# Two transformer layers with feed-forwards, gated dual attention and stick-breaking attention

A Trainium2 kernel in Tile, and a series of changes to it. Each change is traced through the code, then its result is given.

The kernel keeps the activations transposed in eight `x[k]` tiles and runs four feed-forwards, a gated two-branch attention and a stick-breaking attention over them. Weights follow one fixed list, `plan`: `load_ahead` brings chunks into four `wraw` slots on the SP queue, `split_ahead` turns each into a high and a low part in three `wh` and three `wl` slots, and `weight` hands them out in order, checked by an assert. `MANUAL` keeps PE, Activation and SP in written order, while the Vector engine and GpSimd may be reordered; the framework adds the semaphores and gives out slots. `Flow` interleaves a generator of dense matmuls with the attention steps, and its `due` list runs delayed callbacks as `t` advances. PSUM is eight one-bank tiles under one tag, and most temporaries share the 70 slots of tag `sl`.

## The inputs

The reference program's inputs, by name, type and shape:

~~~text
x: float32 [1, 512, 1024]
n1_g: float32 [1, 1024]
ffn1_w_in: float32 [1, 1024, 5632]
ffn1_w_out: float32 [1, 2816, 1024]
n2_g: float32 [1, 1024]
w_in: float32 [1, 1024, 4936]
rel_bias: float32 [1, 8, 257]
w_branch_a: float32 [1, 512, 1024]
w_branch_b: float32 [1, 512, 1024]
w_out: float32 [1, 1024, 1024]
n3_g: float32 [1, 1024]
ffn2_w_in: float32 [1, 1024, 5632]
ffn2_w_out: float32 [1, 2816, 1024]
nf_g: float32 [1024]
l0_ff1_norm_2: float32 [1024]
l0_ff1_w_in_2: float32 [1024, 5632]
l0_ff1_w_out_2: float32 [2816, 1024]
l0_mix_norm_2: float32 [1024]
l0_sb_w_qkv_2: float32 [1024, 3072]
l0_sb_q_norm_2: float32 [64]
l0_sb_k_norm_2: float32 [64]
l0_sb_w_o_2: float32 [1024, 1024]
l0_ff2_norm_2: float32 [1024]
l0_ff2_w_in_2: float32 [1024, 5632]
l0_ff2_w_out_2: float32 [2816, 1024]
l1_ff1_norm_2: float32 [1024]
l1_ff1_w_in_2: float32 [1024, 5632]
l1_ff1_w_out_2: float32 [2816, 1024]
l1_mix_norm_2: float32 [1024]
l1_lru_w_in_2: float32 [1024, 2048]
l1_lru_conv_w_2: float32 [4, 1024]
l1_lru_conv_b_2: float32 [1024]
l1_lru_w_r_2: float32 [16, 64, 64]
l1_lru_b_r_2: float32 [1024]
l1_lru_w_i_2: float32 [16, 64, 64]
l1_lru_b_i_2: float32 [1024]
l1_lru_lambda_2: float32 [1024]
l1_lru_w_o_2: float32 [1024, 1024]
l1_ff2_norm_2: float32 [1024]
l1_ff2_w_in_2: float32 [1024, 5632]
l1_ff2_w_out_2: float32 [2816, 1024]
~~~

## The kernel

This version passes the check below.

~~~python
from contextlib import ExitStack
import numpy as np
import concourse.bass as bass
import concourse.tile as tile
from concourse import mybir
from concourse._compat import with_exitstack
F32 = mybir.dt.float32
F32R = mybir.dt.float32r
AF = mybir.ActivationFunctionType
OP = mybir.AluOpType
PSUM = bass.MemoryType.PSUM
P = 128
S = 512
D = 1024
KD = 8
DFF = 2816
NF = 22
EPS = 1e-6
NEG = -1e30
TAKEN = -3e38
T_QI, T_KI, T_QA, T_KA, T_QB, T_KB, T_GA, T_GB = 0, 4, 5, 9, 13, 17, 18, 26
N_T = 34
VCOLS = 648
VH = 324
G_N1, G_N2, G_N3, G_NF, G_F1, G_MX, G_F2 = range(7)
class Flow:
    def __init__(self):
        self.t = 0
        self.due = []
        self.dense = None
    def at(self, delay, fn):
        self.due.append((self.t + delay, fn))
    def fire(self):
        while True:
            now = [d for d in self.due if d[0] <= self.t]
            if not now:
                return
            self.due = [d for d in self.due if d[0] > self.t]
            for _, fn in now:
                fn()
    def pull(self, n):
        for _ in range(n):
            got = 0 if self.dense is None else next(self.dense, 0)
            self.t += 1
            self.fire()
            if got == 0:
                self.dense = None
            if got != 1:
                return False
        return True
    def settle(self):
        while self.due:
            self.t += 1
            self.fire()
@with_exitstack
def block_kernel(ctx: ExitStack, tc: tile.TileContext, a, out):
    nc = tc.nc
    dve, act, pe, pool = nc.vector, nc.scalar, nc.tensor, nc.gpsimd
    consts = ctx.enter_context(tc.tile_pool(name="consts", bufs=1))
    wpool = ctx.enter_context(tc.tile_pool(name="wpool", bufs=3))
    slots = ctx.enter_context(tc.tile_pool(name="slots", bufs=NSLOT))
    small = ctx.enter_context(tc.tile_pool(name="small", bufs=8))
    psum = ctx.enter_context(tc.tile_pool(name="psum", bufs=8, space=PSUM))
    if MANUAL is not None:
        ctx.enter_context(tc.manual_schedule(**MANUAL))
    def sl(dt=F32):
        return slots.tile([P, S], dt, name="sl", tag="sl")
    def bank():
        return psum.tile([P, S], F32, name="ps", tag="ps")
    plan = []
    for n in range(2 * NF):
        plan.append((a["f1_in"][n], 1024))
    def out_chunks(w):
        for m in range(KD):
            for k0, nk in ((0, 8), (8, 8), (16, 6)):
                plan.append((w[m][:, k0 * P:(k0 + nk) * P], nk * P))
    def v_chunks(w, half):
        for c0, nk in ((0, 3), (3, 3), (6, 2)):
            plan.append((w[half][:, c0 * VH:(c0 + nk) * VH], nk * VH))
    def sv_chunks(half):
        for c in range(4):
            plan.append((a["sb_v"][half][:, c * 1024:(c + 1) * 1024], 1024))
    out_chunks(a["f1_out"])
    v_chunks(a["mix_v"], 0)
    for n in MIX_HEAD:
        plan.append((a["mix_t"][n], 1024))
    v_chunks(a["mix_v"], 1)
    for n in MIX_BODY:
        plan.append((a["mix_t"][n], 1024))
    for m in range(KD):
        plan.append((a["br"][m][:, :512], 512))
    for m in range(KD):
        plan.append((a["br"][m][:, 512:], 512))
    for m in range(KD):
        plan.append((a["w_out"][m], 1024))
    for n in range(2 * NF):
        plan.append((a["f2_in"][n], 1024))
    out_chunks(a["f2_out"])
    for n in range(2 * NF):
        plan.append((a["f3_in"][n], 1024))
    out_chunks(a["f3_out"])
    for kind, n in SB_ORDER:
        if kind == "v":
            sv_chunks(n)
        else:
            plan.append((a["sb_qk"][n], 1024))
            plan.append((a["sb_qk"][8 + n], 1024))
    for m in range(KD):
        plan.append((a["sb_o"][m], 1024))
    for n in range(2 * NF):
        plan.append((a["f4_in"][n], 1024))
    out_chunks(a["f4_out"])
    raws, ready, taken = [], [], [0]
    def load_ahead(most=SPLIT_AHEAD + RAW_BUFS):
        while len(raws) < len(plan) and len(raws) < taken[0] + most:
            src, n = plan[len(raws)]
            raw = wpool.tile([P, 1024], F32, name="wraw", tag="wraw", bufs=RAW_BUFS)
            nc.sync.dma_start(raw[:, :n], src)
            raws.append(raw)
    def split_ahead(most=SPLIT_AHEAD):
        while len(ready) < len(plan) and len(ready) < taken[0] + most:
            c = len(ready)
            raw, n = raws[c], plan[c][1]
            wh = wpool.tile([P, 1024], F32R, name="wh", tag="wh", bufs=SPLIT_AHEAD + 1)
            wl = wpool.tile([P, 1024], F32R, name="wl", tag="wl", bufs=SPLIT_AHEAD + 1)
            act.activation(wh[:, :n], raw[:, :n], AF.Copy)
            dve.tensor_tensor(wl[:, :n], raw[:, :n], wh[:, :n].bitcast(F32), op=OP.subtract)
            ready.append((wh, wl))
            raws[c] = None
            load_ahead()
    def weight(src, n):
        c = taken[0]
        assert str(plan[c][0]) == str(src) and plan[c][1] == n, (c, plan[c], src)
        got = ready[c]
        ready[c] = None
        taken[0] = c + 1
        load_ahead()
        return got
    def split(x):
        h = sl(F32R)
        l = sl(F32R)
        act.activation(h, x, AF.Copy)
        dve.tensor_tensor(l, x, h.bitcast(F32), op=OP.subtract)
        return h, l
    def mm3(ps, wh, wl, xh, xl, start, stop):
        pe.matmul(ps, wh, xh, start=start, stop=False)
        pe.matmul(ps, wh, xl, start=False, stop=False)
        pe.matmul(ps, wl, xh, start=False, stop=stop)
    x = [consts.tile([P, S], F32, name=f"x{k}") for k in range(KD)]
    gains = consts.tile([P, 58], F32, name="gains")
    nc.scalar.dma_start(gains, a["gains"])
    load_ahead(1)
    for k in range(KD):
        nc.sync.dma_start(x[k], a["x"][k])
    load_ahead()
    cmat = consts.tile([P, 4 * P], F32, name="cmat")
    nc.scalar.dma_start(cmat, a["cmat"])
    ones = cmat[:, 0:P]
    ident = cmat[:, P:2 * P]
    later = cmat[:, 2 * P:3 * P]
    halves = cmat[:, 3 * P:4 * P]
    act.preload_act_table_set("natural_log_exp_and_others")
    def gain(n, k):
        return gains[:, n * 8 + k:n * 8 + k + 1]
    epst = consts.tile([P, 1], F32, name="epst")
    dve.memset(epst, EPS)
    def rsqrt(out_t, ps, scale):
        y = sl()
        act.activation(y, ps, AF.Ln, scale=scale, bias=epst)
        act.activation(y, y, AF.Exp, scale=-0.5)
        t = sl()
        dve.scalar_tensor_tensor(t, y, -0.5 * scale, y, op0=OP.mult, op1=OP.mult)
        dve.scalar_tensor_tensor(t, ps, EPS / scale, t, op0=OP.add, op1=OP.mult)
        dve.scalar_tensor_tensor(out_t, t, 1.5, y, op0=OP.add, op1=OP.mult)
    class Norm:
        def __init__(self):
            self.acc = None
        def add(self, t, scale=1.0):
            if self.acc is None:
                self.acc = sl()
                act.activation(self.acc, t, AF.Square, scale=scale)
            else:
                sq = sl()
                act.activation(sq, t, AF.Square, scale=scale)
                dve.tensor_tensor(self.acc, self.acc, sq, op=OP.add)
        def total(self):
            ps = bank()
            pe.matmul(ps, ones, self.acc, start=True, stop=True)
            return ps
        def rstd(self):
            ps = self.total()
            act.preload_act_table_set("natural_log_exp_and_others")
            r = sl()
            rsqrt(r, ps, 1.0 / D)
            return r
    def scaled_split(t, g):
        h = sl(F32R)
        l = sl(F32R)
        act.activation(h, t, AF.Copy, scale=g)
        dve.scalar_tensor_tensor(l, t, g, h.bitcast(F32), op0=OP.mult, op1=OP.subtract)
        return h, l
    def proj(ps, src, n, xs, k0=0, total=KD):
        wh, wl = weight(src, n)
        nk = n // P
        for k in range(nk):
            c = slice(k * P, (k + 1) * P)
            mm3(ps, wh[:, c], wl[:, c], xs[k0 + k][0], xs[k0 + k][1], k0 + k == 0, k0 + k == total - 1)
            if k == nk - 1:
                split_ahead()
            yield 1
    def run(g):
        for _ in g:
            pass
    def ffn(xs, rstd, w_in, w_out, done, lag=2):
        hid = []
        rs = None
        wait = []
        def finish(pg, pu):
            g = sl()
            dve.tensor_tensor(g, pg, rs, op=OP.mult)
            act.activation(g, g, AF.Silu)
            dve.tensor_tensor(g, pu, g, op=OP.mult)
            hid.append(split(g))
        for f in range(NF):
            pg, pu = bank(), bank()
            run(proj(pg, w_in[2 * f], 1024, xs))
            run(proj(pu, w_in[2 * f + 1], 1024, xs))
            wait.append((pg, pu))
            if f == 0:
                rs = rstd()
            if f + 1 >= lag:
                for w in wait:
                    finish(*w)
                wait = []
        for m in range(KD):
            ps = bank()
            for k0, nk in ((0, 8), (8, 8), (16, 6)):
                run(proj(ps, w_out[m][:, k0 * P:(k0 + nk) * P], nk * P, hid, k0, NF))
            t = sl()
            dve.scalar_tensor_tensor(t, ps, 0.5, rs, op0=OP.mult, op1=OP.mult)
            dve.tensor_tensor(x[m], x[m], t, op=OP.add)
            done(m)
    norm = Norm()
    xs = []
    split_ahead(1)
    for k in range(KD):
        xs.append(scaled_split(x[k], gain(G_N1, k)))
    split_ahead()
    for k in range(KD):
        norm.add(x[k])
    later_r = consts.tile([P, P], F32R, name="later_r")
    dve.tensor_copy(later_r, later)
    ones_r = consts.tile([P, P], F32R, name="ones_r")
    dve.tensor_copy(ones_r, ones)
    cc = consts.tile([P, KD], F32, name="cc")
    dve.tensor_tensor(cc, gains[:, G_NF * 8:G_NF * 8 + 8], gains[:, G_F1 * 8:G_F1 * 8 + 8], op=OP.mult)
    qg = consts.tile([P, 1], F32, name="qg")
    dve.tensor_scalar(qg, gains[:, 56:57], 0.125, None, op0=OP.mult)
    adm = consts.tile([P, P], F32, name="adm")
    pool.memset(adm, 0.0)
    pool.memset(adm[0:64, 64:128], NEG)
    nrm2 = Norm()
    hs = []
    def done1(m):
        nrm2.add(x[m])
        hs.append(scaled_split(x[m], gain(G_N2, m)))
    ffn(xs, norm.rstd, a["f1_in"], a["f1_out"], done1)
    F = Flow()
    cs = [sl(), sl()]
    nc.scalar.dma_start(cs[0], a["rope"][0])
    nc.scalar.dma_start(cs[1], a["rope"][1])
    turned = [sl(), sl()]
    for t in turned:
        pool.memset(t, 0.0)
    def column_of(r, out_c):
        pt = bank()
        for b in range(4):
            pe.transpose(pt[:, b * P:(b + 1) * P], r[:, b * P:(b + 1) * P], ident)
        for b in range(4):
            dve.tensor_copy(out_c[:, b:b + 1], pt[:, b * P:b * P + 1])
    rcol = consts.tile([P, 4], F32, name="rcol")
    state = {}
    T = {}
    def evac(ps, scale=1.0):
        t = sl()
        if scale == 1.0:
            dve.tensor_tensor(t, ps, state["r"], op=OP.mult)
        else:
            dve.scalar_tensor_tensor(t, ps, scale, state["r"], op0=OP.mult, op1=OP.mult)
        return t
    def rope(t, n):
        r = turned[0]
        turned.reverse()
        for b in (0, 64):
            nc.scalar.dma_start(r[b:b + 8, :], t[b + 8:b + 16, :])
            nc.scalar.dma_start(r[b + 8:b + 16, :], t[b:b + 8, :])
        def finish():
            u = sl()
            dve.tensor_tensor(u, r, cs[1], op=OP.mult)
            dve.tensor_tensor(t, t, cs[0], op=OP.mult)
            dve.tensor_tensor(t, t, u, op=OP.add)
            T[n] = t
        F.at(5, finish)
    def t_tile(n):
        ps = bank()
        yield from proj(ps, a["mix_t"][n], 1024, hs)
        def finish():
            scale = 0.125 if n < T_KI or T_QA <= n < T_KA or T_QB <= n < T_KB else 1.0
            t = evac(ps, scale)
            if n <= T_KI or T_QB <= n <= T_KB:
                F.at(2, lambda: rope(t, n))
            else:
                T[n] = t
        F.at(1, finish)
    vab = [sl() for _ in range(4)]
    vb = consts.tile([P, 4, 136], F32, name="vb")
    wsc = consts.tile([P, 4, 8], F32, name="wsc")
    def v_tile(half):
        pv = [bank() for _ in range(4)]
        for c0, nk in ((0, 3), (3, 3), (6, 2)):
            wh, wl = weight(a["mix_v"][half][:, c0 * VH:(c0 + nk) * VH], nk * VH)
            for b in range(4):
                for k in range(nk):
                    kk = c0 + k
                    hh, hl = hs[kk][0][:, b * P:(b + 1) * P], hs[kk][1][:, b * P:(b + 1) * P]
                    c = slice(k * VH, (k + 1) * VH)
                    pe.matmul(pv[b][:, :VH], hh, wh[:, c], start=kk == 0, stop=False)
                    pe.matmul(pv[b][:, :VH], hh, wl[:, c], start=False, stop=False)
                    pe.matmul(pv[b][:, :VH], hl, wh[:, c], start=False, stop=kk == KD - 1)
                if b == 3:
                    split_ahead()
                yield 1
        def finish():
            for b in range(4):
                r = rcol[:, b:b + 1]
                if half == 0:
                    dve.tensor_scalar(vb[:, b, :], pv[b][:, :136], r, None, op0=OP.mult)
                    dve.tensor_scalar(vab[b][:, :VH - 136], pv[b][:, 136:VH], r, None, op0=OP.mult)
                else:
                    dve.tensor_scalar(vab[b][:, VH - 136:], pv[b][:, :VH], r, None, op0=OP.mult)
            if half == 0:
                dve.tensor_scalar(wsc, vb[:, :, 128:136], 8.0 ** -0.5, None, op0=OP.mult)
        if half == 0:
            state["r"] = nrm2.rstd()
            F.at(6, lambda: column_of(state["r"], rcol))
            F.at(7, finish)
        else:
            F.at(1, finish)
    def head_dense():
        yield from v_tile(0)
        for n in MIX_HEAD:
            yield from t_tile(n)
    ga = {}
    oa, ob = [None] * 4, [None] * 4
    def body_dense():
        yield from v_tile(1)
        for n in MIX_BODY:
            yield from t_tile(n)
        for m in range(KD):
            ps = bank()
            yield from proj(ps, a["br"][m][:, :512], 512, oa, 0, 4)
            def finish(ps=ps, m=m):
                t = sl()
                act.copy(t, ps)
                ga[m] = t
            F.at(1, finish)
    bmask = [adm, None, None, None]
    def scores():
        rl = {}
        items = [(i, h) for i in (3, 2, 1) for h in range(8)]
        def add(i, h, t):
            n = (i + 1) * P
            dve.scalar_tensor_tensor(bmask[i][:, :n], t[:, :n], wsc[:, i, h:h + 1], bmask[i][:, :n],
                                     op0=OP.mult, op1=OP.add)
        prev = None
        for i, h in items:
            n = (i + 1) * P
            if h == 0:
                bmask[i] = sl()
                pool.memset(bmask[i][:, :n], 0.0)
                pool.memset(bmask[i][0:64, n - 64:n], NEG)
            hr = slice((h % 2) * 64, (h % 2) * 64 + 64)
            ps = bank()
            pe.matmul(ps[:, :n], T[T_QI + h // 2][hr, i * P:(i + 1) * P], T[T_KI][hr, :n], start=True, stop=True)
            t = sl()
            act.activation(t[:, :n], ps[:, :n], AF.Relu)
            if prev is not None:
                add(*prev)
            prev = (i, h, t)
            yield 1
        add(*prev)
        yield 1
    def topk():
        for i in (3, 2, 1):
            n = (i + 1) * P
            sc = bmask[i]
            for _ in range(16):
                m8 = small.tile([P, 8], F32, name="m8")
                dve.max(m8, sc[:, :n])
                yield 1
                dve.match_replace(sc[:, :n], m8, sc[:, :n], TAKEN)
                yield 1
            dve.tensor_scalar(sc[:, :n], sc[:, :n], 0.5 * TAKEN, NEG, op0=OP.is_gt, op1=OP.mult)
            yield 1
    def attention(heads, per_step):
        items = [(h, i) for h in range(len(heads)) for i in range(4)]
        live = {}
        pts = {}
        def front(h, i):
            q, kt, hr, v_of, add_of, emit = heads[h]
            n = (i + 1) * P
            ps = bank()
            pe.matmul(ps[:, :n], q()[hr, i * P:(i + 1) * P], kt()[hr, :n], start=True, stop=True)
            s = sl()
            mx = small.tile([P, 1], F32, name="mx")
            sm = small.tile([P, 1], F32, name="sm")
            dve.tensor_tensor_reduce(s[:, :n], ps[:, :n], add_of(i), -1.0, 3e38, OP.add, OP.min, mx)
            act.activation(s[:, :n], s[:, :n], AF.Exp, bias=mx, scale=-1.0, accum_out=sm)
            live[h, i] = (s, sm)
        def norm_(h, i):
            s, sm = live[h, i]
            n = (i + 1) * P
            dve.reciprocal(sm, sm)
            act.activation(s[:, :n], s[:, :n], AF.Copy, scale=sm)
        def turn(h, i):
            s, _ = live.pop((h, i))
            pt = bank()
            for j in range(i + 1):
                pe.transpose(pt[:, j * P:(j + 1) * P], s[:, j * P:(j + 1) * P], ident)
            if i == 0:
                pts[h] = slots.tile([P, S], F32, name="sl", tag="sl"), sl(), sl(), sl()
            for j in range(i + 1):
                act.copy(pts[h][j][:, i * P:(i + 1) * P], pt[:, j * P:(j + 1) * P])
        def back(h):
            q, kt, hr, v_of, add_of, emit = heads[h]
            po = bank()
            pt = pts.pop(h)
            for j in range(4):
                pe.matmul(po[:, j * P:], v_of(j), pt[j][:, j * P:], start=j == 0, stop=j == 3)
            emit(po, hr)
        for t in range(len(items) + 3):
            if t < len(items):
                front(*items[t])
            if 2 <= t < len(items) + 2:
                turn(*items[t - 2])
            if t >= 3 and items[t - 3][1] == 3:
                back(items[t - 3][0])
            for _ in range(per_step):
                next(tk, 0)
            yield 1
            if t < len(items):
                norm_(*items[t])
    def emitter(store, n):
        box = {}
        def emit(po, hr):
            if "o" not in box:
                box["o"] = sl()
                act.copy(box["o"][hr, :], po[hr, :])
            else:
                act.copy(box["o"][hr, :], po[hr, :])
                store[n] = split(box["o"])
        return emit
    bias = {}
    def bias_of(h):
        bias[h] = sl()
        nc.gpsimd.dma_start(bias[h], a["bias"][h])
        pool.memset(bias[h][0:64, S - 64:S], NEG)
    heads_a, heads_b = [], []
    for n in range(4):
        ea, eb = emitter(oa, n), emitter(ob, n)
        for g in range(2):
            h = 2 * n + g
            hr = slice(g * 64, g * 64 + 64)
            def add_a(i, h=h):
                if i == 0 and h + 2 < 8:
                    bias_of(h + 2)
                return bias[h][:, S - (i + 1) * P:]
            heads_a.append((lambda n=n: T[T_QA + n], lambda n=n: T[T_KA + n], hr,
                            lambda j, n=n: vab[j][:, n * P:(n + 1) * P], add_a, ea))
            heads_b.append((lambda n=n: T[T_QB + n], lambda: T[T_KB], hr, lambda j: vb[:, j, 0:128],
                            lambda i: bmask[i][:, :(i + 1) * P], eb))
    F.dense = head_dense()
    while F.pull(1):
        pass
    F.dense = body_dense()
    F.pull(3)
    bias_of(0)
    bias_of(1)
    credit = 0.0
    def weave(side, rate):
        nonlocal credit
        for _ in side:
            credit += rate
            k = int(credit)
            credit -= k
            F.pull(k)
    weave(scores(), RATE_SC)
    while T_KA not in T:
        F.pull(1)
    F.pull(2)
    tk = topk()
    weave(attention(heads_a + heads_b, 3), RATE_AB)
    while F.pull(1):
        pass
    F.settle()
    mg = []
    def gates(m):
        if m < KD:
            for t in (T[T_GB + m], T[T_GA + m]):
                act.activation(t, t, AF.Sigmoid)
    gates(0)
    gates(1)
    for m in range(KD):
        pb = bank()
        run(proj(pb, a["br"][m][:, 512:], 512, ob, 0, 4))
        gates(m + 2)
        sa, sb = T.pop(T_GA + m), T.pop(T_GB + m)
        pool.tensor_tensor(sa, ga[m], sa, op=OP.mult)
        dve.tensor_tensor(sb, pb, sb, op=OP.mult)
        dve.tensor_tensor(sa, sa, sb, op=OP.add)
        mg.append(split(sa))
    norm = Norm()
    xs = []
    for m in range(KD):
        ps = bank()
        run(proj(ps, a["w_out"][m], 1024, mg))
        dve.tensor_tensor(x[m], ps, x[m], op=OP.add)
        norm.add(x[m])
        xs.append(scaled_split(x[m], gain(G_N3, m)))
    nf, nf1 = Norm(), Norm()
    ys = []
    def done2(m):
        nf.add(x[m])
        nf1.add(x[m], gain(G_NF, m))
        ys.append(scaled_split(x[m], cc[:, m:m + 1]))
    ffn(xs, norm.rstd, a["f2_in"], a["f2_out"], done2)
    def rstd_pair():
        r = nf.rstd()
        ps = nf1.total()
        m1 = sl()
        dve.tensor_tensor(m1, ps, r, op=OP.mult)
        dve.tensor_tensor(m1, m1, r, op=OP.mult)
        r2 = sl()
        rsqrt(r2, m1, 1.0 / D)
        dve.tensor_tensor(r2, r2, r, op=OP.mult)
        state["nf"] = r
        return r2
    nx = Norm()
    zs = []
    def done3(m):
        nx.add(x[m])
        zs.append(scaled_split(x[m], gain(G_MX, m)))
    def ffn3_norm():
        r2 = rstd_pair()
        for m in range(KD):
            dve.scalar_tensor_tensor(x[m], x[m], gain(G_NF, m), state["nf"], op0=OP.mult, op1=OP.mult)
        return r2
    ffn(ys, ffn3_norm, a["f3_in"], a["f3_out"], done3)
    F = Flow()
    v = [[None, None] for _ in range(4)]
    rcol2 = consts.tile([P, 4], F32, name="rcol2")
    Q, K = {}, {}
    def sv_tile(half):
        pv = [bank() for _ in range(4)]
        for c in range(4):
            wh, wl = weight(a["sb_v"][half][:, c * 1024:(c + 1) * 1024], 1024)
            for b in range(4):
                for k in range(2):
                    kk = c * 2 + k
                    hh, hl = zs[kk][0][:, b * P:(b + 1) * P], zs[kk][1][:, b * P:(b + 1) * P]
                    cl = slice(k * S, (k + 1) * S)
                    pe.matmul(pv[b], hh, wh[:, cl], start=kk == 0, stop=False)
                    pe.matmul(pv[b], hh, wl[:, cl], start=False, stop=False)
                    pe.matmul(pv[b], hl, wh[:, cl], start=False, stop=kk == KD - 1)
                    if b == 3 and k == 1:
                        split_ahead()
                    yield 1
        def finish():
            for b in range(4):
                v[b][half] = sl()
                dve.tensor_scalar(v[b][half], pv[b], rcol2[:, b:b + 1], None, op0=OP.mult)
        F.at(1, finish)
    def qk_tile(n, which, g):
        ps = bank()
        yield from proj(ps, a["sb_qk"][n], 1024, zs)
        if "r2" not in state:
            state["r2"] = nx.rstd()
            F.at(7, lambda: column_of(state["r2"], rcol2))
        def first():
            t = sl()
            dve.tensor_tensor(t, ps, state["r2"], op=OP.mult)
            sq = sl()
            act.activation(sq, t, AF.Square)
            F.at(3, lambda: second(t, sq))
        def second(t, sq):
            pm = bank()
            pe.matmul(pm, halves, sq, start=True, stop=True)
            rs = sl()
            rsqrt(rs, pm, 1.0 / 64)
            dve.scalar_tensor_tensor(t, t, g, rs, op0=OP.mult, op1=OP.mult)
            which[n % 8] = t
        F.at(1, first)
    def sb_dense():
        for kind, n in SB_ORDER:
            if kind == "v":
                yield from sv_tile(n)
            else:
                yield from qk_tile(n, Q, qg)
                yield from qk_tile(8 + n, K, gains[:, 57:58])
        for m in range(EARLY):
            early.append((bank(), weight(a["sb_o"][m], 1024)))
            if m == 0:
                split_ahead()
            for k in range(7):
                while os_[k] is None:
                    yield 2
                ps, (wh, wl) = early[m]
                c = slice(k * P, (k + 1) * P)
                mm3(ps, wh[:, c], wl[:, c], *os_[k], k == 0, False)
                yield 1
    early = []
    COLS = {0: (0, 0), 1: (1, 0), 3: (1, 384), 2: (2, 0)}
    os_ = [None] * KD
    def stick():
        live = {}
        o = {}
        def front(h):
            q, k = Q[h // 2], K[h // 2]
            hr = slice((h % 2) * 64, (h % 2) * 64 + 64)
            pz = [bank() for _ in range(3)]
            for sb in (0, 1, 3, 2):
                b, c = COLS[sb]
                w = S - sb * P
                pe.matmul(pz[b][:, c:c + w], k[hr, sb * P:(sb + 1) * P], q[hr, sb * P:], start=True, stop=True)
            return pz
        def soft(pz):
            lb, sh, slo = [], [], []
            ls = []
            for b in range(3):
                w = 256 if b == 2 else S
                l = sl()
                act.activation(l[:, :w], pz[b][:, :w], AF.Abs)
                act.activation(l[:, :w], l[:, :w], AF.Exp, scale=-1.0)
                act.activation(l[:, :w], l[:, :w], AF.Ln, bias=1.0)
                t = sl()
                dve.scalar_tensor_tensor(t[:, :w], pz[b][:, :w], 0.0, l[:, :w], op0=OP.min, op1=OP.subtract)
                lb.append(t)
                dve.scalar_tensor_tensor(l[:, :w], pz[b][:, :w], 0.0, l[:, :w], op0=OP.max, op1=OP.add)
                for sb in range(4):
                    if COLS[sb][0] == b:
                        d = l[:, COLS[sb][1]:COLS[sb][1] + P]
                        pool.affine_select(d, d, pattern=[[1, P]], compare_op=OP.is_gt, fill=0.0,
                                           base=0, channel_multiplier=-1)
                ls.append(l)
            for b in range(3):
                w = (S, 384, 256)[b]
                hh, ll = sl(F32R), sl(F32R)
                act.activation(hh[:, :w], ls[b][:, :w], AF.Copy)
                dve.tensor_tensor(ll[:, :w], ls[b][:, :w], hh[:, :w].bitcast(F32), op=OP.subtract)
                sh.append(hh)
                slo.append(ll)
            return lb, ls, sh, slo
        def middle(sp, sh, slo):
            pc = [bank() for _ in range(3)]
            for sb in (0, 1, 3, 2):
                b, c = COLS[sb]
                for j in range(sb, 4):
                    bj, cj = COLS[j]
                    w = S - j * P
                    dst = pc[b][:, c + (j - sb) * P:c + (j - sb) * P + w]
                    if w == P:
                        pe.matmul(dst, later if j == sb else ones, sp[bj][:, cj:cj + w], start=j == sb, stop=True)
                        continue
                    m = later_r if j == sb else ones_r
                    for part in (sh, slo):
                        pe.matmul(dst, m, part[bj][:, cj:cj + w], start=j == sb and part is sh, stop=False)
            return pc
        def weights(lb, pc):
            for b in range(3):
                w = 256 if b == 2 else S
                dve.tensor_tensor(lb[b][:, :w], lb[b][:, :w], pc[b][:, :w], op=OP.subtract)
                act.activation(lb[b][:, :w], lb[b][:, :w], AF.Exp)
                for sb in range(4):
                    if COLS[sb][0] == b:
                        d = lb[b][:, COLS[sb][1]:COLS[sb][1] + P]
                        pool.affine_select(d, d, pattern=[[1, P]], compare_op=OP.is_gt, fill=0.0,
                                           base=0, channel_multiplier=-1)
        def back(h, lb):
            n = h // 2
            hr = slice((h % 2) * 64, (h % 2) * 64 + 64)
            po = bank()
            for sb in range(4):
                b, c = COLS[sb]
                w = S - sb * P
                pe.matmul(po[:, sb * P:], v[sb][n // 4][:, (n % 4) * P:(n % 4 + 1) * P], lb[b][:, c:c + w],
                          start=sb == 0, stop=sb == 3)
            if h % 2 == 0:
                o[n] = sl()
            act.copy(o[n][hr, :], po[hr, :])
            if h % 2:
                os_[n] = split(o.pop(n))
        H = 16
        for t in range(H + 2):
            if t < H:
                while min(t // 2 + 1, 7) not in K and F.pull(1):
                    pass
                while t // 2 not in K:
                    F.t += 1
                    F.fire()
                pz = front(t)
                live[t] = soft(pz)
            yield 1
            if 1 <= t <= H:
                lb, ls, sh, slo = live[t - 1]
                pc = middle(ls, sh, slo)
                weights(lb, pc)
                live[t - 1] = lb
            yield 1
            if t >= 2:
                while v[0][(t - 2) // 8] is None and F.pull(1):
                    pass
                back(t - 2, live.pop(t - 2))
            yield 1
    F.dense = sb_dense()
    while 0 not in K:
        F.pull(1)
    credit = 0.0
    weave(stick(), RATE_SB)
    while F.pull(1):
        pass
    F.settle()
    norm = Norm()
    xs = []
    for m in range(KD):
        if m < EARLY:
            ps, (wh, wl) = early[m]
            c = slice(7 * P, 8 * P)
            mm3(ps, wh[:, c], wl[:, c], *os_[7], False, True)
            split_ahead()
        else:
            ps = bank()
            run(proj(ps, a["sb_o"][m], 1024, os_))
        dve.tensor_tensor(x[m], ps, x[m], op=OP.add)
        norm.add(x[m])
        xs.append(scaled_split(x[m], gain(G_F2, m)))
    def done4(m):
        nc.sync.dma_start(out[m], x[m])
    ffn(xs, norm.rstd, a["f4_in"], a["f4_out"], done4)
NSLOT = 70
RAW_BUFS = 4
SPLIT_AHEAD = 2
MANUAL = dict(engines={mybir.EngineType.PE, mybir.EngineType.Activation, mybir.EngineType.SP})
RATE_SC = 1.4
RATE_AB = 3.6
RATE_SB = 2.7
EARLY = 3
MIX_HEAD = [T_KI, 0, 1, 2, 3]
MIX_BODY = [T_QA, T_KA, T_QA + 1, T_KA + 1, T_QA + 2, T_KA + 2, T_QA + 3, T_KA + 3, T_QB, T_QB + 1, T_QB + 2,
            T_QB + 3, T_KB] + list(range(T_GA, T_GA + 16))
SB_ORDER = [("q", 0), ("v", 0), ("q", 1), ("q", 2), ("q", 3), ("q", 4), ("q", 5), ("v", 1), ("q", 6), ("q", 7)]
def _tiles(w, order=None):
    kk, n = w.shape
    t = w.reshape(kk // P, P, n // P, P).transpose(2, 1, 0, 3).reshape(n // P, P, kk)
    return np.ascontiguousarray(t if order is None else t[order])
def _cols(w, half):
    n = w.shape[1]
    return np.ascontiguousarray(w.reshape(KD, P, n // half, half).transpose(2, 1, 0, 3).reshape(n // half, P, KD * half))
def _rope_consts():
    inv = np.power(np.float32(500000.0), -np.arange(0, 16, 2, dtype=np.float32) / np.float32(16))
    ang = np.arange(S, dtype=np.float32)[None, :] * inv.astype(np.float32)[:, None]
    c = np.ones((P, S), np.float32)
    s = np.zeros((P, S), np.float32)
    for b in (0, 64):
        c[b:b + 16] = np.concatenate([np.cos(ang)] * 2)
        s[b:b + 16] = np.concatenate([-np.sin(ang), np.sin(ang)])
    return np.stack([c, s]).astype(np.float32)
def _const_mats():
    i = np.arange(P)
    ones = np.ones((P, P), np.float32)
    ident = np.eye(P, dtype=np.float32)
    later = (i[:, None] > i[None, :]).astype(np.float32)
    halves = (i[:, None] // 64 == i[None, :] // 64).astype(np.float32)
    return np.concatenate([ones, ident, later, halves], axis=1)
def _layout(inp):
    g = lambda n: np.asarray(inp[n])
    r = {}
    r["x"] = np.ascontiguousarray(g("x")[0].T.reshape(KD, P, S))
    cols = [g("n1_g")[0], g("n2_g")[0], g("n3_g")[0], g("nf_g"), g("l0_ff1_norm_2"), g("l0_mix_norm_2"),
            g("l0_ff2_norm_2")]
    cols = [c.reshape(KD, P).T for c in cols]
    cols += [np.concatenate([g(n)] * 2)[:, None] for n in ("l0_sb_q_norm_2", "l0_sb_k_norm_2")]
    r["gains"] = np.ascontiguousarray(np.concatenate(cols, axis=1))
    r["cmat"] = _const_mats()
    r["rope"] = _rope_consts()
    pair = np.stack([np.arange(NF), NF + np.arange(NF)], axis=1).ravel()
    for n, wi, wo in (("f1", g("ffn1_w_in")[0], g("ffn1_w_out")[0]), ("f2", g("ffn2_w_in")[0], g("ffn2_w_out")[0]),
                      ("f3", g("l0_ff1_w_in_2"), g("l0_ff1_w_out_2")), ("f4", g("l0_ff2_w_in_2"), g("l0_ff2_w_out_2"))):
        r[n + "_in"] = _tiles(wi, pair)
        r[n + "_out"] = _tiles(wo)
    w = g("w_in")[0]
    ofs = np.cumsum([0, 512, 512, 512, 512, 128, 128, 512, 64, 8, 1024, 1024])
    qa, ka, va, qb, kb, vb, qi, ki, wi, ga, gb = (np.arange(ofs[i], ofs[i + 1]) for i in range(11))
    perm = np.concatenate([np.concatenate([np.arange(h * 64, h * 64 + 64), np.arange((h + 4) * 64, (h + 5) * 64)])
                           for h in range(4)])
    r["mix_t"] = _tiles(w[:, np.concatenate([qi, ki, ki, qa, ka, qb[perm], kb, ga, gb])])
    r["mix_v"] = _cols(w[:, np.concatenate([vb, wi, va])], VH)
    q = np.arange(P)[:, None]
    c = np.arange(S)[None, :]
    r["bias"] = np.ascontiguousarray(g("rel_bias")[0][:, np.clip(384 + q - c, -128, 128) + 128])
    br = [_tiles(g("w_branch_a")[0]), _tiles(g("w_branch_b")[0][perm])]
    r["br"] = np.ascontiguousarray(np.concatenate(br, axis=2))
    r["w_out"] = _tiles(g("w_out")[0])
    wq = g("l0_sb_w_qkv_2")
    r["sb_qk"] = _tiles(wq[:, :2048])
    r["sb_v"] = _cols(wq[:, 2048:], S)
    r["sb_o"] = _tiles(g("l0_sb_w_o_2"))
    return r
def kernel(**inputs):
    import concourse.bacc as bacc
    from concourse.bass_utils import run_bass_kernel_spmd as run
    arrays = _layout(inputs)
    nc = bacc.Bacc("TRN2", target_bir_lowering=False, num_devices=1)
    aps = {n: nc.dram_tensor(f"in_{n}_dram", v.shape, mybir.dt.from_np(v.dtype), kind="ExternalInput").ap()
           for n, v in arrays.items()}
    out = nc.dram_tensor("out_0_dram", (KD, P, S), F32, kind="ExternalOutput").ap()
    with tile.TileContext(nc) as tc:
        block_kernel(tc, aps, out)
    r = run(nc, [{f"in_{n}_dram": v for n, v in arrays.items()}], core_ids=[0])
    o = r.results[0]["out_0_dram"].reshape(D, S)
    return np.ascontiguousarray(o.T).reshape(1, S, D)
~~~

## The check

Each version is built for the chip and then run in the instruction-level simulator with its race detector on. The run must end, and the outputs must be finite and agree with the reference within bounds. A version can fail by a data race (a PSUM bank conflict among them), a semaphore race, a deadlock, NaN or inf, wrong values, a read of memory that it has not written, or a refusal by the build. The simulator fills memory that was never written with NaN and refuses most reads of bytes that still belong to an earlier tile. Tile gives a tile its slot at its first write; tiles of one tag take their slots in the order in which the code first writes them, while other ready work may be reordered; a deadlock over slots is found when the kernel is built.

## Change 1, to the kernel above

~~~diff
--- before.py
+++ after.py
@@ -149,10 +149,11 @@
     x = [consts.tile([P, S], F32, name=f"x{k}") for k in range(KD)]
     gains = consts.tile([P, 58], F32, name="gains")
     nc.scalar.dma_start(gains, a["gains"])
-    load_ahead(1)
+    raw0 = None
     for k in range(KD):
-        nc.sync.dma_start(x[k], a["x"][k])
-    load_ahead()
+        (nc.scalar if k % 2 else nc.sync).dma_start(x[k], a["x"][k])
+        if k == 1:
+            load_ahead()
     cmat = consts.tile([P, 4 * P], F32, name="cmat")
     nc.scalar.dma_start(cmat, a["cmat"])
     ones = cmat[:, 0:P]
~~~

The loads of `x[k]` now alternate between the `nc.sync` and `nc.scalar` queues, and one full `load_ahead()` follows `x[1]`, replacing `load_ahead(1)` before the loop and `load_ahead()` after it. Two things are to be checked: whether every `wraw` slot that `load_ahead()` waits for is released by work not needing a later `x[k]`, and whether every `x[k]` has landed before `scaled_split` reads it.

`load_ahead()` runs with `taken[0]` at 0, so it writes six loads, `raws[0]` to `raws[5]`, against `RAW_BUFS = 4`. On SP the order is `x[0]`, the six raws, then `x[2]`, `x[4]`, `x[6]`, and `MANUAL` keeps SP and Activation in written order. On Activation, `split_ahead(1)` copies `raws[0]`; then come the eight copies of `scaled_split(x[k], gain(G_N1, k))`; only the `split_ahead()` after that loop copies `raws[1]`. The first split needs no `x[k]`, so `raws[0]` is freed and `raws[4]` takes its slot. The four slots now belong to `raws[1]` to `raws[4]`, and `raws[5]` waits for `raws[1]`.

Each `scaled_split` waits for the load of its `x[k]`, so no stale value is read. That wait closes the circle. `raws[5]` needs the copy of `raws[1]`; that copy stands behind the copy of `x[2]` on Activation; the copy of `x[2]` needs its load; and that load stands behind `raws[5]` on SP. No `wraw` slot is released again, and the build ends in a deadlock.

Verdict: it deadlocks.

Result: the version deadlocked.

~~~text
DeadlockException: Deadlock detected!
Tile wraw_94 (needed by I-95, InstDMACopy from kernel.py::118) is waiting for a slot of tag 'wraw' (without tag= or offset=, a tile's tag is its name) of pool 'wpool' (bufs=4); all of that tag's slots are held by wraw_86, wraw_88, wraw_90, wraw_92.
If the tiles on a line above must be live at the same time, raise bufs= for their tag or give some of them another tag.
  line 827, in kernel: with tile.TileContext(nc) as tc:
~~~

## Change 2, to the kernel above

This one passes the check and is taken as given; a later change starts from it.

~~~diff
--- before.py
+++ after.py
@@ -40,13 +40,11 @@
                 fn()
     def pull(self, n):
         for _ in range(n):
-            got = 0 if self.dense is None else next(self.dense, 0)
+            if self.dense is None or next(self.dense, 0) == 0:
+                self.dense = None
+                return False
             self.t += 1
             self.fire()
-            if got == 0:
-                self.dense = None
-            if got != 1:
-                return False
         return True
     def settle(self):
         while self.due:
~~~

## Change 3, on top of change 2

~~~diff
--- before.py
+++ after.py
@@ -109,14 +109,14 @@
         plan.append((a["f4_in"][n], 1024))
     out_chunks(a["f4_out"])
     raws, ready, taken = [], [], [0]
-    def load_ahead(most=SPLIT_AHEAD + RAW_BUFS):
-        while len(raws) < len(plan) and len(raws) < taken[0] + most:
+    def load_ahead():
+        while len(raws) < len(plan) and len(raws) < taken[0] + SPLIT_AHEAD + RAW_BUFS:
             src, n = plan[len(raws)]
             raw = wpool.tile([P, 1024], F32, name="wraw", tag="wraw", bufs=RAW_BUFS)
             nc.sync.dma_start(raw[:, :n], src)
             raws.append(raw)
-    def split_ahead(most=SPLIT_AHEAD):
-        while len(ready) < len(plan) and len(ready) < taken[0] + most:
+    def split_ahead():
+        while len(ready) < len(plan) and len(ready) < taken[0] + SPLIT_AHEAD:
             c = len(ready)
             raw, n = raws[c], plan[c][1]
             wh = wpool.tile([P, 1024], F32R, name="wh", tag="wh", bufs=SPLIT_AHEAD + 1)
@@ -147,10 +147,11 @@
     x = [consts.tile([P, S], F32, name=f"x{k}") for k in range(KD)]
     gains = consts.tile([P, 58], F32, name="gains")
     nc.scalar.dma_start(gains, a["gains"])
-    load_ahead(1)
+    raw0 = None
     for k in range(KD):
-        nc.sync.dma_start(x[k], a["x"][k])
-    load_ahead()
+        (nc.scalar if k % 2 else nc.sync).dma_start(x[k], a["x"][k])
+        if k == 1:
+            load_ahead()
     cmat = consts.tile([P, 4 * P], F32, name="cmat")
     nc.scalar.dma_start(cmat, a["cmat"])
     ones = cmat[:, 0:P]
@@ -240,12 +241,14 @@
             done(m)
     norm = Norm()
     xs = []
-    split_ahead(1)
     for k in range(KD):
         xs.append(scaled_split(x[k], gain(G_N1, k)))
-    split_ahead()
-    for k in range(KD):
-        norm.add(x[k])
+        if k < 2:
+            split_ahead()
+    def rstd1():
+        for k in range(KD):
+            norm.add(x[k])
+        return norm.rstd()
     later_r = consts.tile([P, P], F32R, name="later_r")
     dve.tensor_copy(later_r, later)
     ones_r = consts.tile([P, P], F32R, name="ones_r")
@@ -262,7 +265,7 @@
     def done1(m):
         nrm2.add(x[m])
         hs.append(scaled_split(x[m], gain(G_N2, m)))
-    ffn(xs, norm.rstd, a["f1_in"], a["f1_out"], done1)
+    ffn(xs, rstd1, a["f1_in"], a["f1_out"], done1, lag=3)
     F = Flow()
     cs = [sl(), sl()]
     nc.scalar.dma_start(cs[0], a["rope"][0])
@@ -605,18 +608,6 @@
             else:
                 yield from qk_tile(n, Q, qg)
                 yield from qk_tile(8 + n, K, gains[:, 57:58])
-        for m in range(EARLY):
-            early.append((bank(), weight(a["sb_o"][m], 1024)))
-            if m == 0:
-                split_ahead()
-            for k in range(7):
-                while os_[k] is None:
-                    yield 2
-                ps, (wh, wl) = early[m]
-                c = slice(k * P, (k + 1) * P)
-                mm3(ps, wh[:, c], wl[:, c], *os_[k], k == 0, False)
-                yield 1
-    early = []
     COLS = {0: (0, 0), 1: (1, 0), 3: (1, 384), 2: (2, 0)}
     os_ = [None] * KD
     def stick():
@@ -730,14 +721,8 @@
     norm = Norm()
     xs = []
     for m in range(KD):
-        if m < EARLY:
-            ps, (wh, wl) = early[m]
-            c = slice(7 * P, 8 * P)
-            mm3(ps, wh[:, c], wl[:, c], *os_[7], False, True)
-            split_ahead()
-        else:
-            ps = bank()
-            run(proj(ps, a["sb_o"][m], 1024, os_))
+        ps = bank()
+        run(proj(ps, a["sb_o"][m], 1024, os_))
         dve.tensor_tensor(x[m], ps, x[m], op=OP.add)
         norm.add(x[m])
         xs.append(scaled_split(x[m], gain(G_F2, m)))
@@ -751,7 +736,6 @@
 RATE_SC = 1.4
 RATE_AB = 3.6
 RATE_SB = 2.7
-EARLY = 3
 MIX_HEAD = [T_KI, 0, 1, 2, 3]
 MIX_BODY = [T_QA, T_KA, T_QA + 1, T_KA + 1, T_QA + 2, T_KA + 2, T_QA + 3, T_KA + 3, T_QB, T_QB + 1, T_QB + 2,
             T_QB + 3, T_KB] + list(range(T_GA, T_GA + 16))
~~~

Startup loads of `x` use two queues around one `load_ahead()`, first splits and norm sums move, the first `ffn` uses `lag=3`, and the early `sb_o` path goes. Two things are to be checked: whether the `wraw` slots `load_ahead()` needs are freed without waiting for `x[2]` or later, and whether the open `pg`/`pu` banks plus the bank of `rstd1` fit in `psum`.

`load_ahead()` after `x[1]` writes six loads on SP, behind `x[0]` and ahead of `x[2]`. With four slots, `raws[4]` and `raws[5]` need `raws[0]` and `raws[1]` freed. `split_ahead()` at `k` 0 splits both, because `SPLIT_AHEAD = 2`, and three `wh` and `wl` slots hold the two pairs. On Activation the only `x[k]` copy ahead of them is that of `x[0]`, whose load leads the raws. Both slots come free without `x[2]`.

With `lag=3` the open banks are two for `f` 0, one for `total()` in `rstd1`, and two each for `f` 1 and 2: 7 of 8 before the first `finish`. The next `pg` takes the eighth. The `pu` after it waits for a bank to be released: that of `total()` once `rsqrt` has read it, or the first `pg` once `finish` has read it, which needs `rs`; the work for `rs` stands earlier on PE and Activation.

With the early path gone, `proj` takes `sb_o` in `plan` order, 0 to 7. `sb_dense` now ends with `K[7]` still due, and at `t` 14 the loop `while t // 2 not in K:` raises `F.t` until it is set.

Verdict: it passes the check.

Result: the version passed the check.

## Change 4, to the kernel above

~~~diff
--- before.py
+++ after.py
@@ -732,14 +732,8 @@
     norm = Norm()
     xs = []
     for m in range(KD):
-        if m < EARLY:
-            ps, (wh, wl) = early[m]
-            c = slice(7 * P, 8 * P)
-            mm3(ps, wh[:, c], wl[:, c], *os_[7], False, True)
-            split_ahead()
-        else:
-            ps = bank()
-            run(proj(ps, a["sb_o"][m], 1024, os_))
+        ps = bank()
+        run(proj(ps, a["sb_o"][m], 1024, os_))
         dve.tensor_tensor(x[m], ps, x[m], op=OP.add)
         norm.add(x[m])
         xs.append(scaled_split(x[m], gain(G_F2, m)))
~~~

The last `sb_o` loop now runs a fresh `bank()` and a full `proj` for every `m`, while `sb_dense` still fills `early` for the first `EARLY` values. Two things are to be checked: whether `plan[taken[0]]` is the chunk of `a["sb_o"][m]` at each `weight` call, and whether `ready` holds a split pair at that index.

`plan` holds 292 chunks before `a["sb_o"]`: 68 for each of the first three feed-forwards, 64 for the mixing layer with its projections, and 24 for `sb_qk` and `sb_v`. `sb_dense` still calls `weight(a["sb_o"][m], 1024)` for `m` 0, 1 and 2, and it is exhausted by the end of the `while F.pull(1)` after `stick`, since every `os_` it waits for is set by then. `taken[0]` is therefore 295, and `plan[295]` is `a["sb_o"][3]`. The last loop starts at `m` 0, and its `proj` asks `weight` for `a["sb_o"][0]`. The strings differ, so `assert str(plan[c][0]) == str(src) and plan[c][1] == n` fails.

`ready` has a second fault at that index. The last `qk_tile` leaves it 294 long, and the `split_ahead()` at `m` 0 makes it 295. `m` 1 and 2 split nothing, so `ready[295]` does not exist, and `proj` would split only after its own `weight` call. The assert stands before `got = ready[c]`, so it is met first. The build stops while the kernel is traced, before any scheduling.

Verdict: the build refuses it.

Result: the version was refused by the build.

~~~text
AssertionError: (295, (AP(tensor=DRamTensorHandle(name='in_sb_o_dram', shape=VecI64([8, 128, 1024]), dtype=dt.float32, base_partition=0, manual_sbuf_range=None, manual_base_name=None, donated_from=None), offset=393216, ap=[[1024, 128], [1, 1024]], const_val=None, runtime_checks=(), dep_tracking_offset=None), 1024), AP(tensor=DRamTensorHandle(name='in_sb_o_dram', shape=VecI64([8, 128, 1024]), dtype=dt.float32, base_partition=0, manual_sbuf_range=None, manual_base_name=None, donated_from=None), offset=0, ap=[[1024, 128], [1, 1024]], const_val=None, runtime_checks=(), dep_tracking_offset=None))
  line 736, in block_kernel: run(proj(ps, a["sb_o"][m], 1024, os_))
  line 212, in run: for _ in g:
  line 203, in proj: wh, wl = weight(src, n)
  line 133, in weight: assert str(plan[c][0]) == str(src) and plan[c][1] == n, (c, plan[c], src)
~~~

## Change 5, to the kernel above

~~~diff
--- before.py
+++ after.py
@@ -609,8 +609,7 @@
                 yield from qk_tile(8 + n, K, gains[:, 57:58])
         for m in range(EARLY):
             early.append((bank(), weight(a["sb_o"][m], 1024)))
-            if m == 0:
-                split_ahead()
+            split_ahead()
             for k in range(7):
                 while os_[k] is None:
                     yield 2
@@ -753,7 +752,7 @@
 RATE_SC = 1.4
 RATE_AB = 3.6
 RATE_SB = 2.7
-EARLY = 3
+EARLY = 2
 MIX_HEAD = [T_KI, 0, 1, 2, 3]
 MIX_BODY = [T_QA, T_KA, T_QA + 1, T_KA + 1, T_QA + 2, T_KA + 2, T_QA + 3, T_KA + 3, T_QB, T_QB + 1, T_QB + 2,
             T_QB + 3, T_KB] + list(range(T_GA, T_GA + 16))
~~~

`EARLY` goes from 3 to 2, and `sb_dense` calls `split_ahead()` after every early `weight` call instead of only the first. Two things are to be checked: whether each `wh` and `wl` slot these splits need is released without work that follows them on the Activation engine, and whether `ready` holds the next `sb_o` chunk when the last loop reaches `proj`.

`wh` has `SPLIT_AHEAD + 1`, that is 3, slots. At `m` 0 the pairs of `sb_o` 0, 1 and 2 hold all three. `m` 1 begins once `os_[6]` exists, in the `F.pull(k)` that follows `back(13)`, and its `split_ahead()` writes the Activation copy for `sb_o` 3, a fourth `wh`. That copy needs the slot of `sb_o` 0, whose last reader is the `mm3` with `*os_[7]` in the last loop.

`os_[7]` comes from `back(15)`, two values of `t` later in `stick`. Its `act.copy` and the copy in `split` stand behind the blocked copy, as `MANUAL` keeps Activation in order. So the copy waits for the slot, the slot for `mm3`, `mm3` for `os_[7]`, and `os_[7]` for the copy. `sb_o` 1 and 2 are also still to be read in the last loop. `wraw` stalls too: `sb_o` 3 to 6 hold its four slots, and the load of `sb_o` 7 waits for the blocked split.

`ready` is 296 long when `proj` asks for index 294 at `m` 2, so tracing succeeds, and the build then deadlocks over slots.

Verdict: it deadlocks.

Result: the version deadlocked.

~~~text
DeadlockException: Deadlock detected!
Tile wraw_13113 (needed by I-13114, InstDMACopy from kernel.py::118) is waiting for a slot of tag 'wraw' (without tag= or offset=, a tile's tag is its name) of pool 'wpool' (bufs=4); all of that tag's slots are held by wraw_12443, wraw_12489, wraw_12608, wraw_12734.
Tile wh_13115 (needed by I-13117, InstActivation from kernel.py::126) is waiting for a slot of tag 'wh' (without tag= or offset=, a tile's tag is its name) of pool 'wpool' (bufs=3); all of that tag's slots are held by wh_12603, wh_12729, wh_12736.
If the tiles on a line above must be live at the same time, raise bufs= for their tag or give some of them another tag.
  line 825, in kernel: with tile.TileContext(nc) as tc:
~~~
